# A change to a kernel

A Trainium2 kernel in raw Bass. Each change is traced through the code before it is run; then its result is given, and at the end why.

## The inputs

From the reference program:

~~~python
D_MODEL = 2048
BATCH = 1
SEQ = 512
DEPTH = 1
MIX_W = D_MODEL
POOL_W = MIX_W // 4
POOL_WINDOWS = (2, 4, 8, 16)
POOL_GROUP = POOL_W // len(POOL_WINDOWS)
GLA_W = MIX_W // 4
GLA_HEADS = 4
GLA_DV = GLA_W // GLA_HEADS
GLA_DK = GLA_DV // 2
GLA_RANK = 16
GLA_GATE_NORM = 16.0
GLA_CHUNK = 64
NSA_W = MIX_W // 2
NSA_HEAD_DIM = 64
NSA_HEADS = NSA_W // NSA_HEAD_DIM
NSA_GROUPS = 4
NSA_KV_W = NSA_GROUPS * NSA_HEAD_DIM
CMP_BLOCK = 32
CMP_STRIDE = 16
CMP_HIDDEN = 256
SLC_BLOCK = 64
N_SELECT = 16
WINDOW = 512
NSA_QBLOCK = 32
FORCE_BONUS = 100.0
FFN_HIDDEN = -(-8 * D_MODEL // (3 * 256)) * 256
EPS = 1e-6
IN_SIZES = (
    POOL_W,
    GLA_HEADS * GLA_DK,
    GLA_HEADS * GLA_DK,
    GLA_W,
    GLA_W,
    GLA_RANK,
    NSA_W,
    NSA_KV_W, NSA_KV_W,
    NSA_KV_W, NSA_KV_W,
    NSA_KV_W, NSA_KV_W,
    NSA_HEADS * 3,
)
IN_W = sum(IN_SIZES)
kernel_name = 'hybrid_pool_gla_nsa_block'
_drawn_inputs = setup_inputs
def setup_inputs(seed: int = 0) -> dict:
    key = jax.random.key(seed)
    ks = jax.random.split(key, 20)
    f32 = jnp.float32
    nrm = lambda k, shape, scale: jax.random.normal(k, shape, f32) * scale
    L, D = DEPTH, D_MODEL
    return {
        'x': nrm(ks[0], (BATCH, SEQ, D), 1.0),
        'c': nrm(ks[1], (BATCH, D), 1.0),
        'norm_mix_gain': 1.0 + nrm(ks[2], (L, D), 0.05),
        'norm_ffn_gain': 1.0 + nrm(ks[3], (L, D), 0.05),
        'w_mod': nrm(ks[4], (L, D, 6 * D), 0.5 * D ** -0.5),
        'b_mod': nrm(ks[5], (L, 6 * D), 0.02),
        'w_in': nrm(ks[6], (L, D, IN_W), D ** -0.5),
        'w_out': nrm(ks[7], (L, MIX_W, D), MIX_W ** -0.5),
        'pool_w': nrm(ks[8], (L, len(POOL_WINDOWS), POOL_GROUP, POOL_GROUP), POOL_GROUP ** -0.5),
        'pool_scale': 1.0 + nrm(ks[9], (L, POOL_W), 0.1),
        'gla_w_gk_up': nrm(ks[10], (L, GLA_RANK, GLA_HEADS * GLA_DK), GLA_RANK ** -0.5),
        'gla_b_gk': nrm(ks[11], (L, GLA_HEADS * GLA_DK), 0.02),
        'gla_norm_gain': 1.0 + nrm(ks[12], (L, GLA_DV), 0.05),
        'nsa_q_gain': 1.0 + nrm(ks[13], (L, NSA_HEAD_DIM), 0.05),
        'nsa_k_gain': 1.0 + nrm(ks[14], (L, 3, NSA_HEAD_DIM), 0.05),
        'nsa_cmp_pos': nrm(ks[15], (L, 2, CMP_BLOCK, NSA_HEAD_DIM), 0.02),
        'nsa_cmp_w1': nrm(ks[16], (L, 2, CMP_BLOCK * NSA_HEAD_DIM, CMP_HIDDEN), (CMP_BLOCK * NSA_HEAD_DIM) ** -0.5),
        'nsa_cmp_w2': nrm(ks[17], (L, 2, CMP_HIDDEN, NSA_HEAD_DIM), CMP_HIDDEN ** -0.5),
        'w_ffn_in': nrm(ks[18], (L, D, 2 * FFN_HIDDEN), D ** -0.5),
        'w_ffn_out': nrm(ks[19], (L, FFN_HIDDEN, D), FFN_HIDDEN ** -0.5),
    }
def setup_inputs(seed=0):
    import zlib
    import numpy as np
    out = dict(_drawn_inputs(seed))
    spreads = {}
    factors = {'norm_mix_gain': 4.135,
     'norm_ffn_gain': 3.877,
     'pool_scale': 4.072,
     'gla_w_gk_up': 3.573,
     'gla_b_gk': 38.889,
     'gla_norm_gain': 8.0,
     'nsa_q_gain': 8.0,
     'nsa_k_gain': 8.0,
     'nsa_cmp_pos': 34.26}
    for name, (base, spread) in spreads.items():
        noise = np.random.default_rng([zlib.crc32(name.encode()), seed]).standard_normal(out[name].shape)
        drawn = base * np.exp(spread * noise) if base else spread * noise
        out[name] = jnp.asarray(drawn.astype(out[name].dtype))
    for name, factor in factors.items():
        out[name] = (out[name] * factor).astype(out[name].dtype)
    return out
~~~

## The kernel

This version passes the check below. Parts that the changes do not touch are left out, as marked.

~~~python
from contextlib import ExitStack
import numpy as np
import concourse.bass as bass
from concourse import mybir
P = 128
D = 2048
S = 512
T = S // P
KD = D // P
U = 512
FFN = -(-8 * D // (3 * 256)) * 256
FG = FFN // (4 * P)
H, G, DH = 16, 4, 64
R = H // G
NCMP = 32
CST = 16
LH = 4
LEVELS = (64, 32, 16, 8, 4, 2, 1)
POOL_WINDOWS = (2, 4, 8, 16)
EPS = 1e-6
FAR = 1e30
UNITS_IN = 16 + 4 + 8 * KD
UNITS_OUT = 4 * KD
UNITS_FFN = 2 * KD + 16
UNITS = UNITS_IN + UNITS_OUT + FG * UNITS_FFN
RAW = 8
SPLIT = 4
V_C, V_GMIX, V_GFFN, V_B, V_GKB, V_PSC, V_SLOPE, V_POS, V_END = 0, 16, 32, 48, 144, 146, 150, 166, 198
M_SHA, M_SCA, M_GA, M_SCF, M_SHF, M_GF = 0, 16, 32, 48, 64, 80
R_QG, R_KG, R_GLA, R_END = 0, 64, 256, 384
F32, F32R, U32 = mybir.dt.float32, mybir.dt.float32r, mybir.dt.uint32
ALU = mybir.AluOpType
ACT = mybir.ActivationFunctionType
AX = mybir.AxisListType
class Chain:
    def __init__(self, eng, sem):
        self.eng, self.sem, self.n, self.off = eng, sem, 0, 0
    def __call__(self, ins):
        self.n += 1
        ins.then_inc(self.sem, 1)
        self.eng.wait_ge(self.sem, self.off + self.n)
    def enter(self, i, per):
        self.start, self.per, self.off = self.n, per, i * per
    def leave(self, count):
        assert self.n - self.start == self.per, (self.n - self.start, self.per)
        self.n, self.off = self.start + count * self.per, 0
def layer_kernel(nc, xt, wstream, mstream, vecs, rows, tabs, cmp_tab, up, pool_w, w1, w2, out):
    with ExitStack() as ctx:
        def sem(name):
            return ctx.enter_context(nc.semaphore(name))
        place = [16512]
        def at(name, shape, dt=F32, offset=None):
            size = int(np.prod(shape[1:])) * 4
            if offset is None:
                offset = place[0]
                place[0] += -(-size // 32) * 32
            assert offset + size <= 229344, name
            return nc.alloc_sbuf_tensor_at(name, shape, dt, offset=offset)
# ... lines 59 to 61 left out
        ident = at("ident", [P, P])
        ones = at("ones", [P, P])
# ... lines 64 to 70 left out
        KB = 1024
# ... lines 72 to 141 left out
        pT = at("pT", [P, 2, S])
# ... lines 143 to 162 left out
        ps = ctx.enter_context(nc.psum_tensor("ps", [P, 8, U], F32))
# ... lines 164 to 180 left out
                                                       sem("kd_saved"), sem("o_psum"))
        o_squared, o_copied, g_silu = sem("o_squared"), sem("o_copied"), sem("g_silu")
        pool_pe, pool_act = sem("pool_pe"), sem("pool_act")
        xs_shift, bd_zeroed, c_saved, c_gt, c_hid, c_hsaved, c_out, c_dve, c_act = (
            sem(n) for n in ("xs_shift", "bd_zeroed", "c_saved", "c_gt", "c_hid", "c_hsaved", "c_out", "c_dve", "c_act"))
        qk_var, qk_std, qk_norm = (sem(n) for n in ("qk_var", "qk_std", "qk_norm"))
        n_qk, n_tr, n_hi, n_lo = sem("n_qk"), sem("n_tr"), sem("n_hi"), sem("n_lo")
        kc_hi, kc_lo, k_zeroed, rq_ready, pool_own = (sem(n) for n in (
            "kc_hi", "kc_lo", "k_zeroed", "rq_ready", "pool_own"))
        s_psum, s_saved, p_ready, pt_psum, pt_saved, pt_saved_dve, pv_done = (sem(n) for n in (
            "s_psum", "s_saved", "p_ready", "pt_psum", "pt_saved", "pt_saved_dve", "pv_done"))
        cs_psum, cs_ready, cp_ready, cpt_psum, cpt_saved, cpv_done, o_read, o_saved = (sem(n) for n in (
            "cs_psum", "cs_ready", "cp_ready", "cpt_psum", "cpt_saved", "cpv_done", "o_read", "o_saved"))
        m_psum, m_hi, m_lo, mixed = sem("m_psum"), sem("m_hi"), sem("m_lo"), sem("mixed")
        x1_landed, x1_ready, x1_sq, x1_summed, u_ready, f_var, f_std, f_v, f_hi, f_ready = (sem(n) for n in (
            "x1_landed", "x1_ready", "x1_sq", "x1_summed", "u_ready", "f_var", "f_std", "f_v", "f_hi", "f_ready"))
        gate_done, gate_saved, up_saved, h_hi, h_lo, y_done, y_added = (sem(n) for n in (
            "gate_done", "gate_saved", "up_saved", "h_hi", "h_lo", "y_done", "y_added"))
        stored = sem("stored")
        block = ctx.enter_context(nc.Block())
        U_LG, U_N, U_OUT, U_FFN = 16, 20, UNITS_IN, UNITS_IN + UNITS_OUT
        units = [(g, t, r, b) for g in range(G) for t in range(T) for r in range(R) for b in range(2)]
        NU = len(units)
        PREP_AT = (8, 12, 16, 20, 24, 28)
        t_users = []
        for n in range(NU):
            t_users.append(("unit", n))
            if n // 32 + 1 < G and n % 32 in PREP_AT:
                t_users.append(("prep", 6 * (n // 32 + 1) + PREP_AT.index(n % 32)))
        t_place = {user: i for i, user in enumerate(t_users)}
        def t_bank(user):
            return 3 + t_place[user] % 2
        def on_vector(n):
            return units[n][1] >= 2 and units[n][3] == 1
        vec_saves = [sum(on_vector(i) for i in range(n + 1)) for n in range(NU)]
        act_saves = [n + 1 - vec_saves[n] for n in range(NU)]
        def prep_bank(g, step):
            return (4, 5, 6, 7, 2, 3)[step] if g == 0 else t_bank(("prep", 6 * g + step))
        POOL_ROWS = (3, 5, 2, 0, 3, 5, 4, 0, 3, 5, 4, 2, 4, 5, 3, 0)
        MOD_SUMS_IN = (95, 104, 114, 120)
        MOD_COUNT = (2, 4, 2, 0, 1, 4, 3, 0, 0, 2, 3, 2, 2, 3, 0, 0, 0, 0, 0, 0)
        MOD_WITH = [range(68 + sum(MOD_COUNT[:i]), 68 + sum(MOD_COUNT[:i + 1])) for i in range(20)]
        @block.sync
        def _(sp):
            def load_units(j, slot, wait=True):
                if wait:
                    sp.wait_ge(unit_ready, 2 * j - 6)
                sp.dma_start(raw[:, 2 * slot:2 * slot + 2, :].rearrange("p a b -> p (a b)"),
                             wstream[bass.ds(j * P, P), :]).then_inc(raw_landed[slot], 16)
            def load_mod(m, slot, wait=True, shared=None):
                if wait:
                    sp.wait_ge(mod_used, m - 3)
                    if shared is not None:
                        sp.wait_ge(shared, m - 3)
                sp.dma_start(modw[:, slot, :], mstream[bass.ds(m * P, P), :]).then_inc(mod_landed[slot], 16)
            sp.dma_start(vec[:, :], vecs).then_inc(small_landed, 16)
            sp.dma_start(ident[:, :], tabs[:, 0:P]).then_inc(small_landed, 16)
            sp.dma_start(ones[:, :], tabs[:, P:2 * P]).then_inc(small_landed, 16)
            for n in range(4):
                sp.dma_start(xT[:, 4 * n:4 * n + 4, :].rearrange("p a b -> p (a b)"),
# ... lines 241 to 286 left out
        def _(pool):
            def low_parts(first, stop):
                with pool.Fori(first, stop) as i:
                    for r in range(8):
                        s = r % SPLIT
                        pool.wait_ge(unit_hi, 8 * i + r + 1)
                        nc.gpsimd.tensor_tensor(wlo[:, s, :], raw[:, r, :], whi[:, s, :].bitcast(F32),
                                                ALU.subtract).then_inc(unit_ready, 1)
            TT = nc.gpsimd.tensor_tensor
            def low_part(u):
                pool.wait_ge(unit_hi, u + 1)
                TT(wlo[:, u % SPLIT, :], raw[:, u % 8, :], whi[:, u % SPLIT, :].bitcast(F32),
                   ALU.subtract).then_inc(unit_ready, 1)
            low_parts(0, U_OUT // 8)
            for u in range(U_OUT // 8 * 8, U_OUT):
                low_part(u)
            def gains(g):
                if g:
                    pool.wait_ge(n_tr, 6 * g)
                q_gain = row[:, R_QG:R_QG + DH].unsqueeze(1).to_broadcast([P, T * R, DH])
                for a in range(2):
                    TT(qn[:, :, :, a, :].rearrange("p t r d -> p (t r) d"),
                       q_tok[:, g, :, :].rearrange("p t (r d) -> p (t r) d", d=DH), q_gain, ALU.mult)
                for b in range(2):
                    k_gain = row[:, R_KG + (1 + b) * DH:R_KG + (2 + b) * DH].unsqueeze(1).to_broadcast([P, T, DH])
                    for a in range(2):
                        ins = TT(kn[:, :, (2 * b + a) * DH:(2 * b + a + 1) * DH],
                                 kv_tok[b][:, :, g * DH:(g + 1) * DH], k_gain, ALU.mult)
                ins.then_inc(n_qk, 1)
            own = Chain(pool, pool_own)
            def mod_row(n):
                q, d, e = 12 + n // 16, n % 16 // 2, n % 2
                if e == 0:
                    pool.wait_ge(mod_landed[d % 4], 32 * q + 16 * (d // 4 + 1))
                src = modw[:, d % 4, e * U:(e + 1) * U]
                scal = cact[:, 2 * d + e:2 * d + e + 1].to_broadcast([P, U])
                acc = pmod[q - 12][:, :]
                if d == 0 and e == 0:
                    own(TT(acc, src, scal, ALU.mult))
                    return
                own(TT(src, src, scal, ALU.mult))
                ins = TT(acc, acc, src, ALU.add)
                if e == 0:
                    own(ins)
                else:
                    ins.then_inc(mod_used, 1)
                    pool.wait_ge(mod_used, 8 * q + d + 1)
            def add_branches(tile):
                pool.wait_ge(o_read, tile + 1)
                own(TT(oacc[:, 0, :], oacc[:, 0, :], oacc[:, 1, :], ALU.add))
                TT(q_tok[:, tile // T, tile % T, :], oacc[:, 0, :], oacc[:, 2, :], ALU.add).then_inc(o_saved, 1)
            pool.wait_ge(qk_norm, 2)
            pool.wait_ge(c_gt, 32)
            gains(0)
            for u in range(U_OUT, U_OUT + 4):
                low_part(u)
            gains(1)
            pool.wait_ge(mod_read, 13)
            row_at = 0
            for tile in range(T * G):
                if tile == 2:
                    pool.wait_ge(rq_ready, 1)
                    q_j = q_tok[:, 2:4, :, :].rearrange("p g t (r d) -> p (g t r) d", d=DH)
                    TT(q_j, q_j, rq[:, 1, :].unsqueeze(2).to_broadcast([P, 2 * T * R, DH]), ALU.mult).then_inc(qk_norm, 1)
                    pool.wait_ge(qk_norm, 3)
                if tile in (3, 7):
                    gains(tile // 4 + 2)
                for n in range(row_at, row_at + POOL_ROWS[tile]):
                    mod_row(n)
                row_at += POOL_ROWS[tile]
                add_branches(tile)
            low_parts((U_OUT + 4) // 8, UNITS // 8)
            for u in range(UNITS // 8 * 8, UNITS):
                low_part(u)
        def used(u):
            return u + SPLIT
        @block.tensor
        def _(pe):
            def passes(acc, xa, xb, wa, wb, x_stationary, first, last):
                for n, (xo, wo) in enumerate(((xa, wa), (xb, wa), (xa, wb))):
                    lhs, rhs = (xo, wo) if x_stationary else (wo, xo)
                    ins = nc.tensor.matmul(acc, lhs, rhs, start=first and n == 0, stop=last and n == 2)
                return ins
            def token_block(u0, xH, xL, nk, bank, free, after, shifted):
                for k in range(nk):
                    s = k % SPLIT
                    pe.wait_ge(unit_ready, u0 + (k + 1))
                    for t in range(T):
                        if k == 0:
                            pe.wait_ge(*free(t))
                            if shifted:
                                pe.wait_ge(xs_shift, t + 1)
                        tok = slice(t * P, (t + 1) * P)
                        ins = passes(ps[:, bank + t, :], xH[:, k, tok], xL[:, k, tok], whi[:, s, :], wlo[:, s, :],
                                     True, k == 0, k == nk - 1)
                        if t == T - 1:
                            ins.then_inc(unit_used, 1)
                        elif k == nk - 1:
                            ins.then_inc(tile_done, 1)
                    after(k)
# ... lines 387 to 418 left out
            def sum_squares(k):
                pe.wait_ge(sq_ready, k + 1)
                nc.tensor.matmul(ps[:, 0, :], ones[:, :], xsq[:, k % 2, :], start=k == 0,
                                 stop=k == KD - 1).then_inc(sq_summed, 1)
            def square_pair(d):
                sum_squares(2 * d)
                sum_squares(2 * d + 1)
# ... lines 426 to 430 left out
            def sum_columns(q, bank):
                pe.wait_ge(mod_used, 8 * q + 8)
                pe.wait_ge(mod_read, q + 1)
                for j in range(4):
                    ins = nc.tensor.matmul(ps[:, bank, j:j + 1], macc[:, j * P:(j + 1) * P], ones[:, 0:1],
                                           start=True, stop=True)
                ins.then_inc(mod_summed, 1)
            def sum_pool_columns(bank):
                pe.wait_ge(mod_used, 120)
                for i in range(3):
                    for j in range(4):
                        ins = nc.tensor.matmul(ps[:, bank, 4 * i + j:4 * i + j + 1], pmod[i][:, j * P:(j + 1) * P],
                                               ones[:, 0:1], start=True, stop=True)
                ins.then_inc(mod_summed, 3)
# ... lines 445 to 454 left out
            def gate_inputs():
                pe.wait_ge(gla_const, 16 * 5)
                pe.wait_ge(act_gla, 1)
                pe.wait_ge(proj_saved, 4)
                for f in range(2):
                    ins = nc.tensor.matmul(ps[:, 4 + f, :], upw[0:16, f * P:(f + 1) * P], lgT[0:16, :], start=True,
                                           stop=True)
                ins.then_inc(pe_gla, 1)
                for t in range(T):
                    ins = nc.tensor.transpose(ps[:, 6, t * 64:(t + 1) * 64], lgT[0:64, t * P:(t + 1) * P],
                                              ident[0:64, 0:64])
                ins.then_inc(pe_gla, 1)
# ... lines 467 to 481 left out
            def decayed_keys():
                pe.wait_ge(lev_qk, 8)
                pe.wait_ge(lev_cp, 30)
                for t in range(T):
                    for f in range(2):
                        ins = nc.tensor.transpose(ps[:, 4 + t // 2, (t % 2) * 256 + f * P:(t % 2) * 256 + (f + 1) * P],
                                                  kd[0][:, f, t * P:(t + 1) * P], ident[:, :])
                ins.then_inc(kd_psum, 1)
# ... lines 490 to 528 left out
            def pool_mix(g):
                pe.wait_ge(pool_act, g + 1)
                nc.tensor.matmul(ps[:, 4 + g, :], poolw[:, g * P:(g + 1) * P], poolD[:, g, :],
                                 start=True, stop=True).then_inc(pool_pe, 1)
            def compress(v, i):
                if i == 0:
# ... lines 535 to 546 left out
            def beside(n):
                if n == 0:
                    gate_inputs()
                elif n < 5:
                    level_part(0, n - 1)
                elif 10 <= n < 38:
                    level_part(1 + (n - 10) // 4, (n - 10) % 4)
                elif n == 39:
                    decayed_keys()
                elif 40 <= n < 44:
                    linear_attention(n - 40)
                elif 48 <= n < 52:
                    pool_windows(n - 48)
                elif 52 <= n < 56:
                    pool_mix(n - 52)
                elif 66 <= n < 74:
                    compress(0, 2 * (n - 66))
                elif n == 75:
                    pe.wait_ge(c_hsaved, 1)
                    pe.wait_ge(w2_landed, 16)
                    for m in range(2):
                        ins = nc.tensor.matmul(ps[:, 6, 0:DH], hid[:, m, :], w2s[:, 0, m, :], start=m == 0, stop=m == 1)
                    ins.then_inc(c_out, 1)
                elif n == 78:
                    pe.wait_ge(c_dve, 1)
                    nc.tensor.transpose(ps[:, 7, 0:P], kcn[:, :, :].rearrange("p a b -> p (a b)"),
                                        ident[:, :]).then_inc(c_out, 1)
                elif 79 <= n < 87:
                    compress(1, 2 * (n - 79))
                elif 88 <= n < 92:
                    g = n - 88
                    pe.wait_ge(c_act, g + 1)
                    pe.wait_ge(c_dve, 2)
                    for m in range(2):
                        ins = nc.tensor.matmul(ps[:, 6 + g % 2, 0:DH], hrep[:, m, :], w2s[:, 1, m, :],
                                               start=m == 0, stop=m == 1)
                    ins.then_inc(c_out, 1)
                elif n in MOD_SUMS_IN:
                    if n == MOD_SUMS_IN[0]:
                        pe.wait_ge(c_saved, 1)
                    sum_columns(8 + MOD_SUMS_IN.index(n), 7)
            for i in range(8):
                u0 = U_N + KD * i
                if i == 3:
                    column_block(u0, hmH, hmL, lambda c: (proj_saved, 4 * i + c + 1), lambda k: (hm_ready, KD), 0,
                                 after=lambda k: beside(KD * i + k))
                else:
                    token_block(u0, hmH, hmL, KD, 0, lambda t: (proj_saved, 4 * i + t + 1),
                                after=lambda k: beside(KD * i + k), shifted=i == 4)
            def pt_done(n):
                if on_vector(n):
                    pe.wait_ge(pt_saved_dve, vec_saves[n])
                else:
                    pe.wait_ge(pt_saved, act_saves[n])
            def t_free(user):
                if t_place[user] >= 2:
                    kind, i = t_users[t_place[user] - 2]
                    if kind == "unit":
                        pt_done(i)
                    else:
                        pe.wait_ge(n_lo, i + 1)
            def prep(g, step):
                bank = prep_bank(g, step)
                if step == 0:
                    pe.wait_ge(n_qk, g + 1)
                if g == 0 and step >= 4:
                    pe.wait_ge(proj_saved, 36)
                if g:
                    t_free(("prep", 6 * g + step))
                for i in range(4):
                    if step < 2:
                        src = kn[:, i, step * P:(step + 1) * P]
                    else:
                        src = qn[:, step - 2, i, :, :].rearrange("p a d -> p (a d)")
                    ins = nc.tensor.transpose(ps[:, bank, i * P:(i + 1) * P], src, ident[:, :])
                ins.then_inc(n_tr, 1)
            def scores(n):
                g, t, r, b = units[n]
                if r == 0 and b == 0:
                    pe.wait_ge(n_lo, 6 if g == 0 else 6 * g + t + 3)
                if n < 3:
                    pe.wait_ge(proj_saved, 36)
                    pe.wait_ge(k_zeroed, 1)
                else:
                    pe.wait_ge(s_saved, n - 2)
                w = (S, 3 * P, 3 * P, S)[t]
                q_ = qs[g % 2][:, t, r * P:(r + 1) * P]
                nc.tensor.matmul(ps[:, n % 3, 0:w], q_, kA[g % 2][:, b, 0:w], start=True, stop=False)
                nc.tensor.matmul(ps[:, n % 3, 0:w], q_, kB[g % 2][:, b, 0:w], start=False,
                                 stop=True).then_inc(s_psum, 1)
            def cmp_scores(tile):
                g, t = tile // T, tile % T
                if tile:
                    pe.wait_ge(o_read, tile)
                else:
                    pe.wait_ge(kc_lo, 1)
                key = slice(g * NCMP, (g + 1) * NCMP)
                for r in range(R):
                    q_ = qs[g % 2][:, t, r * P:(r + 1) * P]
                    dst = ps[:, 7, r * NCMP:(r + 1) * NCMP]
                    nc.tensor.matmul(dst, q_, kcA[:, key], start=True, stop=False)
                    ins = nc.tensor.matmul(dst, q_, kcB[:, key], start=False, stop=True)
                ins.then_inc(cs_psum, 1)
            def cmp_transpose(tile):
                pe.wait_ge(cp_ready, tile + 1)
                nc.tensor.transpose(ps[:, 7, P:2 * P], pc[:, :], ident[:, :]).then_inc(cpt_psum, 1)
            def cmp_values(tile):
                pe.wait_ge(cpt_saved, tile + 1)
                nc.tensor.matmul(ps[:, 7, 256:512], pcT[:, :], bd[:, tile // T, :], start=True,
                                 stop=True).then_inc(cpv_done, 1)
            def transposes(n):
                t = units[n][1]
                pe.wait_ge(p_ready, n + 1)
                t_free(("unit", n))
                for c in range(t + 1):
                    ins = nc.tensor.transpose(ps[:, t_bank(("unit", n)), c * P:(c + 1) * P],
                                              pbuf[:, n % 2, c * P:(c + 1) * P], ident[:, :])
                ins.then_inc(pt_psum, 1)
            def values(n):
                g, t, r, b = units[n]
                pt_done(n)
                if r == 0 and b == 0 and T * g + t >= 2:
                    pe.wait_ge(o_read, T * g + t - 1)
                for c in range(t + 1):
                    v_b = kv_tok[b][:, c, G * DH + g * DH:G * DH + (g + 1) * DH]
                    ins = nc.tensor.matmul(ps[:, 5 + t % 2, b * 256 + r * DH:b * 256 + (r + 1) * DH],
                                           pT[:, n % 2, c * P:(c + 1) * P], v_b, start=c == 0, stop=c == t)
                ins.then_inc(pv_done, 1)
            pe.wait_ge(c_saved, 1)
            for step in range(6):
# ... lines 677 to 679 left out
            for n in range(NU + 4):
                tile, m = n // 8, n % 32
                if n + 3 < NU:
                    scores(n + 3)
                if n < NU:
                    transposes(n)
                if 1 <= n <= NU:
                    values(n - 1)
                if n % 8 == 6 and n < NU:
                    cmp_scores(tile)
                if n % 8 == 1 and tile:
                    cmp_transpose(tile - 1)
                if n % 8 == 2 and tile:
                    cmp_values(tile - 1)
                if n // 32 + 1 < G and m in PREP_AT:
                    prep(n // 32 + 1, PREP_AT.index(m))
            pe.wait_ge(o_saved, 16)
            for k in range(4, KD):
                if k >= 8:
                    pe.wait_ge(m_lo, k - 3)
                for t in range(T):
                    if k < 8:
                        src = v_tok[:, t, (k - 4) * P:(k - 3) * P]
                    else:
                        src = q_tok[:, (k - 8) // 2, t, k % 2 * P:(k % 2 + 1) * P]
                    ins = nc.tensor.transpose(ps[:, 4 + k % 4, t * P:(t + 1) * P], src, ident[:, :])
                ins.then_inc(m_psum, 1)
            def weight_unit(u, s, bank, kq, xH, xL, nk, ready=None):
                pe.wait_ge(unit_ready, u + 1)
                for kk in range(4):
                    k = 4 * kq + kk
                    if ready is not None:
                        pe.wait_ge(*ready(k))
                    col = slice(kk * P, (kk + 1) * P)
                    ins = passes(ps[:, bank, :], xH[:, k, :], xL[:, k, :], whi[:, s, col], wlo[:, s, col],
                                 False, k == 0, k == nk - 1)
                ins.then_inc(unit_used, 1)
            def norm_sum(c):
                pe.wait_ge(x1_sq, c + 1)
                nc.tensor.matmul(ps[:, 7, :], ones[:, :], x1sq[:, c % 2, :], start=c == 0,
                                 stop=c == KD - 1).then_inc(x1_summed, 1)
            for c in range(KD):
# ... lines 722 to 734 left out
            def hf_ready(k):
                return f_ready, k + 1
# ... lines 737 to 747 left out
            def gate_tile(u, n, p):
                pe.wait_ge(gate_saved, n - 1)
                for kq in range(4):
                    weight_unit(u + kq, kq, 2 * (p % 2), kq, hfH, hfL, KD)
            def up_tile(u, n, p):
                pe.wait_ge(up_saved, n - 1)
                for kq in range(4):
                    weight_unit(u + kq, kq, 2 * (p % 2) + 1, kq, hfH, hfL, KD)
            def down_tiles(u, g):
                for d in range(KD):
                    pe.wait_ge(y_added, 16 * g + d + 1)
                    weight_unit(u + d, d % 4, 4 + d % 4, 0, huH, huL, 4,
                                (lambda k: (h_lo, 4 * g + (k + 1))) if d == 0 else None)
            with pe.Fori(0, FG - 1) as j:
                base = U_FFN + 32 + UNITS_FFN * j
                gate_tile(base, 4 * j + 4, 0)
                down_tiles(base + 4, j)
                up_tile(base + 20, 4 * j + 4, 0)
                for p in range(1, 4):
                    gate_tile(base + 24 + 8 * (p - 1), 4 * j + (4 + p), p)
                    up_tile(base + 28 + 8 * (p - 1), 4 * j + (4 + p), p)
            down_tiles(UNITS - 16, FG - 1)
        @block.scalar
        def _(act):
            A = nc.scalar.activation
            def split(rounds, first, stop):
                for k in range(first, stop):
                    if k % 2 == 0:
                        act.wait_ge(raw_landed[k % 8 // 2], 16 * rounds + 16 * (k // 8 + 1))
                    act.wait_ge(unit_used, 8 * rounds + (k + 1))
                    A(whi[:, k % SPLIT, :], raw[:, k % 8, :], ACT.Copy).then_inc(unit_hi, 1)
# ... lines 779 to 812 left out
            def high(u):
                if u % 2 == 0:
                    act.wait_ge(raw_landed[u % 8 // 2], 16 * (u // 8 + 1))
                act.wait_ge(unit_used, u + 1)
                A(whi[:, u % SPLIT, :], raw[:, u % 8, :], ACT.Copy).then_inc(unit_hi, 1)
# ... lines 818 to 833 left out
            def compress_hidden(v):
                act.wait_ge(c_hid, v + 1)
                for m in range(2):
                    ins = A(hid[:, m, :], ps[:, 4 + m, 0:P], ACT.Silu)
                ins.then_inc(c_hsaved, 1)
            def repeat_hidden(g):
                for r in range(R):
                    ins = A(hrep[:, :, r * 32:(r + 1) * 32], hid[:, :, g * 32:(g + 1) * 32], ACT.Copy)
                ins.then_inc(c_act, 1)
# ... lines 843 to 931 left out
            def prep_high(g, step):
                act.wait_ge(n_tr, 6 * g + step + 1)
                if step == 0 and g >= 2:
                    act.wait_ge(s_psum, 32 * (g - 1))
                    act.wait_ge(cs_psum, T * (g - 1))
                dst = kA[g % 2][:, step, :] if step < 2 else qs[g % 2][:, step - 2, :]
                A(dst, ps[:, prep_bank(g, step), :], ACT.Copy).then_inc(n_hi, 1)
            def exps(n):
                g, t, r, b = units[n]
                w = (t + 1) * P
                act.wait_ge(s_saved, n + 1)
                if n >= 2:
                    act.wait_ge(pt_psum, n - 1)
                A(pbuf[:, n % 2, 0:w], sbuf[:, n % 4, 0:w], ACT.Exp, bias=mneg[:, n % 32:n % 32 + 1], scale=-1.0,
                  accum_out=den[:, t, r, 1 + b:2 + b]).then_inc(p_ready, 1)
            def save_pt(n):
                w = (units[n][1] + 1) * P
                act.wait_ge(pt_psum, n + 1)
                if n >= 2:
                    act.wait_ge(pv_done, n - 1)
                A(pT[:, n % 2, 0:w], ps[:, t_bank(("unit", n)), 0:w], ACT.Copy).then_inc(pt_saved, 1)
            for step in range(6):
                prep_high(0, step)
            A(kcA[:, :], kcT[:, :], ACT.Copy).then_inc(kc_hi, 1)
            exps(0)
            for n in range(NU + 3):
                tile, m = n // 8, n % 32
                if n + 1 < NU:
                    exps(n + 1)
                if n < NU and not on_vector(n):
                    save_pt(n)
                if n % 8 == 0 and tile:
                    act.wait_ge(cs_ready, tile)
                    A(pc[:, :], sc[:, :], ACT.Exp, scale=-1.0).then_inc(cp_ready, 1)
                if n % 8 == 1 and tile:
                    act.wait_ge(cpt_psum, tile)
                    A(pcT[:, :], ps[:, 7, P:2 * P], ACT.Copy).then_inc(cpt_saved, 1)
                if n // 32 + 1 < G and m in PREP_AT:
                    prep_high(n // 32 + 1, PREP_AT.index(m))
                if n == 16:
                    act.wait_ge(qk_var, 3)
                    A(rq[:, 1, :], rq[:, 1, :], ACT.Sqrt).then_inc(qk_std, 1)
            act.wait_ge(o_saved, 16)
            for k in range(KD):
# ... lines 976 to 985 left out
            def square(c):
                act.wait_ge(x1_ready, c + 1)
                if c >= 2:
                    act.wait_ge(x1_summed, c - 1)
                A(x1sq[:, c % 2, :], x1T[:, c, :], ACT.Square).then_inc(x1_sq, 1)
# ... lines 991 to 998 left out
            def hf_high(k):
                act.wait_ge(f_v, k + 1)
                A(hfH[:, k, :], uT[:, k, :], ACT.Identity,
                  bias=modc[:, M_SHF + k:M_SHF + k + 1]).then_inc(f_hi, 1)
            FIRST = (U_FFN + 4) // 8
            def gate_act(n, b):
                act.wait_ge(gate_saved, n)
                act.wait_ge(up_saved, n - 1)
                A(gsil[:, b % 2, :], ps[:, 2 * (b % 2), :], ACT.Silu).then_inc(gate_saved, 1)
            def h_high(n, b):
                act.wait_ge(up_saved, n + 1)
                A(huH[:, b, :], hfull[:, b % 2, :], ACT.Copy).then_inc(h_hi, 1)
            for k in range(4):
# ... lines 1012 to 1021 left out
            split(FIRST, 21, 23)
            act.wait_ge(up_saved, 1)
            A(gsil[:, 0, :], ps[:, 4, :], ACT.Silu).then_inc(gate_saved, 1)
            h_high(1, 1)
            split(FIRST, 23, 25)
            h_high(2, 2)
            split(FIRST, 25, 28)
            act.wait_ge(up_saved, 2)
            A(gsil[:, 1, :], ps[:, 6, :], ACT.Silu).then_inc(gate_saved, 1)
            split(FIRST, 28, 32)
# ... lines 1032 to 1045 left out
        def _(dve):
            own = Chain(dve, dve_own)
            V = nc.vector
# ... lines 1049 to 1065 left out
            def add_mod(q):
                for d in range(8):
                    mod_step(q, d, 0)
                    mod_step(q, d, 1)
# ... lines 1070 to 1117 left out
            def finish_mod(q, bank):
                dve.wait_ge(mod_summed, q + 1)
                V.tensor_tensor(modc[:, bass.ds(32 + 4 * (q - 8), 4)], ps[:, bank, 0:4],
                                vec[:, bass.ds(V_B + 32 + 4 * (q - 8), 4)], ALU.add).then_inc(mod_read, 1)
                dve.wait_ge(mod_read, q + 2)
# ... lines 1123 to 1150 left out
            def halves(a, hs):
                return a.rearrange("p f s -> p (f s)").rearrange("p (n a s) -> p n a s", a=2, s=hs)
            def decay(l):
                hs = LEVELS[l - 1]
                e = halves(ee[l % 2][:, :, :], hs)
                b = bc.rearrange("p (n a s) -> p n a s", a=2, s=hs)
                ref = b[:, :, 0, hs - 1:hs].to_broadcast([P, S // hs, hs])
                if l >= 3:
                    dve.wait_ge(lev_qk, l - 2)
                V.tensor_tensor(e[:, :, 0, :], ref, b[:, :, 0, :], ALU.subtract)
                V.tensor_tensor(e[:, :, 1, :], b[:, :, 1, :], ref, ALU.subtract).then_inc(lev_e, 1)
            def weigh(l):
                hs = LEVELS[l - 1]
                dve.wait_ge(lev_exp, l)
                if l >= 3:
                    dve.wait_ge(lev_att, 4 * (l - 2) + 4)
                e = halves(ee[l % 2][:, :, :], hs)
                qv, kv = halves(qkT[:, 0:2, :], hs), halves(qkT[:, 2:4, :], hs)
                qo, ko = halves(qd[l % 2][:, :, :], hs), halves(kd[l % 2][:, :, :], hs)
                V.tensor_tensor(ko[:, :, 0, :], kv[:, :, 0, :], e[:, :, 0, :], ALU.mult)
                V.tensor_tensor(qo[:, :, 1, :], qv[:, :, 1, :], e[:, :, 1, :], ALU.mult).then_inc(lev_qk, 1)
            def copies(l):
                for t in range(T):
                    dve.wait_ge(lev_att, 4 * l + t + 1)
                    mask = gmask[:, l:l + 1, :].bitcast(U32).to_broadcast([P, LH, P])
                    src = ps[:, 4 + t, :].rearrange("p (h i) -> p h i", h=LH)
                    if l:
                        dve.wait_ge(lev_cp, 4 * l - 4 + t + 1)
                    V.copy_predicated(att[:, t * LH:(t + 1) * LH, :], mask, src).then_inc(lev_cp, 1)
# ... lines 1180 to 1293 left out
            def square_queries(half):
                q_h = q_tok[:, 2:4, 2 * half:2 * half + 2, :]
                own(V.tensor_tensor(nsq2[:, :, :, :], q_h, q_h, ALU.mult))
                dst = rq[:, 1, :].rearrange("p (g t r) -> p g t r", g=2, t=T)[:, :, 2 * half:2 * half + 2, :]
                own(V.tensor_reduce(dst.rearrange("p g t r -> p g (t r)"),
                                    nsq2[:, :, :, :].rearrange("p g t (r d) -> p g (t r) d", d=DH), AX.X, ALU.add))
                if half:
                    V.tensor_scalar(rq[:, 1, :], rq[:, 1, :], 1.0 / DH, EPS, ALU.mult, ALU.add).then_inc(qk_var, 1)
            def invert_queries():
                dve.wait_ge(qk_std, 3)
                own(V.reciprocal(rq[:, 1, :], rq[:, 1, :]))
                V.tensor_scalar(rq[:, 1, :], rq[:, 1, :], -DH ** -0.5, None, ALU.mult).then_inc(rq_ready, 1)
            def prep_low(g, step):
                bank = prep_bank(g, step)
                dve.wait_ge(n_hi, 6 * g + step + 1)
                if step < 2:
                    V.tensor_tensor(kB[g % 2][0:64, step, :], ps[0:64, bank, :],
                                    kA[g % 2][0:64, step, :].bitcast(F32), ALU.subtract).then_inc(n_lo, 1)
                else:
                    low = qs[g % 2][64:128, step - 2, :]
                    V.tensor_tensor(low, ps[64:128, bank, :], low.bitcast(F32), ALU.subtract).then_inc(n_lo, 1)
            def bias(g, r):
                own(V.tensor_scalar(biasT[:, r, :], dist[:, :], vec[:, V_SLOPE + g * R + r:V_SLOPE + g * R + r + 1],
                                    None, ALU.mult))
            def cmp_soft(tile):
                g, t = tile // T, tile % T
                dve.wait_ge(nsa_const, 16)
                dve.wait_ge(cs_psum, tile + 1)
                if tile:
                    dve.wait_ge(cp_ready, tile)
                own(V.tensor_tensor(sc[:, :], ps[:, 7, 0:R * NCMP], cmpb[:, t, g * R * NCMP:(g + 1) * R * NCMP], ALU.add))
                s3 = sc[:, :].rearrange("p (r n) -> p r n", r=R)
                own(V.tensor_reduce(mc[:, :], s3, AX.X, ALU.min))
                own(V.tensor_scalar(mc[:, :], mc[:, :], 1e-6 * FAR, None, ALU.min))
                V.tensor_tensor(s3, s3, mc[:, :].unsqueeze(2).to_broadcast([P, R, NCMP]),
                                ALU.subtract).then_inc(cs_ready, 1)
            def cmp_sum(tile):
                t = tile % T
                dve.wait_ge(cp_ready, tile + 1)
                own(V.tensor_reduce(den[:, t, :, 0], pc[:, :].rearrange("p (r n) -> p r n", r=R), AX.X, ALU.add))
                own(V.tensor_scalar(den[:, t, :, 0], den[:, t, :, 0], 1e-30, None, ALU.max))
            def combine(tile):
                g, t = tile // T, tile % T
                dve.wait_ge(p_ready, 8 * (tile + 1))
                own(V.reciprocal(coef[:, t, :, :], den[:, t, :, :]))
                gt_t = gN[:, t, 16 + g * 12:28 + g * 12].rearrange("p (r b) -> p r b", b=3)
                own(V.tensor_tensor(coef[:, t, :, :], coef[:, t, :, :], gt_t, ALU.mult))
                dve.wait_ge(pv_done, 8 * (tile + 1))
                dve.wait_ge(cpv_done, tile + 1)
                if tile:
                    dve.wait_ge(o_saved, tile)
                for b in range(3):
                    src = ps[:, 7, 256:512] if b == 0 else ps[:, 5 + t % 2, (b - 1) * 256:b * 256]
                    ins = V.tensor_tensor(oacc[:, b, :].rearrange("p (r d) -> p r d", r=R),
                                          src.rearrange("p (r d) -> p r d", r=R),
                                          coef[:, t, :, b:b + 1].to_broadcast([P, R, DH]), ALU.mult)
                ins.then_inc(o_read, 1)
# ... lines 1351 to 1354 left out
            for step in range(6):
                prep_low(0, step)
            V.memset(mc[:, :], 0.0).then_inc(k_zeroed, 1)
            dve.wait_ge(dist_landed, 16)
# ... lines 1359 to 1363 left out
            def reduce_scores(n):
                g, t, r, b = units[n]
                m, w = n % 32, (t + 1) * P
                dve.wait_ge(s_psum, n + 1)
                if n >= 4:
                    dve.wait_ge(p_ready, n - 3)
                dve.sem_inc(dve_steps, 1)
                V.tensor_tensor_reduce(out=sbuf[:, n % 4, 0:w], in0=ps[:, n % 3, 0:w], in1=biasT[:, r, S - w:S],
                                       scale=1.0, scalar=3e38, op0=ALU.add, op1=ALU.min,
                                       accum_out=mneg[:, m:m + 1]).then_inc(s_saved, 1)
            def save_pt(n):
                w = (units[n][1] + 1) * P
                dve.wait_ge(pt_psum, n + 1)
                if n >= 2:
                    dve.wait_ge(pv_done, n - 1)
                V.tensor_copy(pT[:, n % 2, 0:w], ps[:, t_bank(("unit", n)), 0:w]).then_inc(pt_saved_dve, 1)
            for n in range(NU + 7):
                tile, m = n // 8, n % 32
                if n < NU:
                    reduce_scores(n)
                if 0 <= n - 4 < NU and on_vector(n - 4):
                    save_pt(n - 4)
                if 0 <= n - 5 < NU - 32 and (n - 5) % 32 in PREP_AT:
                    prep_low((n - 5) // 32 + 1, PREP_AT.index((n - 5) % 32))
                if n % 8 == 2 and tile:
                    cmp_soft(tile - 1)
                if n % 8 == 5 and tile:
                    cmp_sum(tile - 1)
                if n % 8 == 6 and tile:
                    combine(tile - 1)
                if n // 32 + 1 < G and m >= 26:
                    r, b = units[n][2:]
                    if b == 0 or r == R - 1:
                        dve.wait_ge(s_saved, n + b)
                        bias(n // 32 + 1, r - 1 + b)
                if n in (10, 13):
                    square_queries((n - 10) // 3)
                if n == 18:
                    invert_queries()
            dve.wait_ge(mod_used, 120)
            for k in range(KD):
                dve.wait_ge(m_hi, k + 1)
                src = poolT[:, k, :] if k < 4 else ps[:, 4 + k % 4, :]
                V.tensor_tensor(mixL[:, k, :], src, mixH[:, k, :].bitcast(F32), ALU.subtract).then_inc(m_lo, 1)
            def finish_pool_mod(bank):
                dve.wait_ge(mod_summed, 15)
                V.tensor_tensor(modc[:, 48:60], ps[:, bank, 0:12], vec[:, V_B + 48:V_B + 60], ALU.add).then_inc(mod_read, 3)
                dve.wait_ge(mod_read, 16)
            dve.wait_ge(x1_landed, 16 * 4)
            for c in range(KD):
# ... lines 1414 to 1418 left out
                for n in range(4 * c, 4 * c + 4):
                    if n % 8 == 0 and n:
                        finish_mod(14 + n // 8, 6)
                    if n == 8:
# ... lines 1423 to 1429 left out
            def hf_value(k):
                V.scalar_tensor_tensor(out=uT[:, k, :], in0=x1T[:, k, :], scalar=acol[:, k:k + 1], in1=ps[:, 7, :],
                                       op0=ALU.mult, op1=ALU.mult).then_inc(f_v, 1)
# ... lines 1433 to 1444 left out
            def hidden(n, b, bank):
                dve.wait_ge(gate_saved, n + 1)
                V.tensor_tensor(hfull[:, b % 2, :], gsil[:, b % 2, :], ps[:, bank, :], ALU.mult).then_inc(up_saved, 1)
            def hidden_low(n, b):
                dve.wait_ge(up_saved, n + 1)
                dve.wait_ge(h_hi, n + 1)
                V.tensor_tensor(huL[:, b, :], hfull[:, b % 2, :], huH[:, b, :].bitcast(F32),
                                ALU.subtract).then_inc(h_lo, 1)
# ... lines 1453 to 1460 left out
            def add_down(g, used_at):
                for d in range(KD):
                    dve.wait_ge(unit_used, used_at + (d + 1))
                    dve.wait_ge(y_added, 16 * g + (d + 4))
                    V.scalar_tensor_tensor(out=x1T[:, d, :], in0=ps[:, 4 + d % 4, :],
                                           scalar=modc[:, M_GF + d:M_GF + d + 1], in1=x1T[:, d, :],
                                           op0=ALU.mult, op1=ALU.add).then_inc(y_added, 1)
# ... lines 1468 to 1498 left out
    units = np.zeros((UNITS, P, U), np.float32)
    def k_tiles(w):
        return w.reshape(-1, P, w.shape[1])
# ... lines 1502 to 1509 left out
    def column_tile(w, c):
        tile = w[:, c * P:(c + 1) * P]
        return tile.reshape(-1, 4, P, P).transpose(0, 2, 1, 3).reshape(-1, P, U)
    gate = [column_tile(w_f, c) for c in range(4 * FG)]
    up = [column_tile(w_f, 4 * FG + c) for c in range(4 * FG)]
    def down(g):
        return np.concatenate([column_tile(w_y[4 * P * g:4 * P * (g + 1)], d) for d in range(KD)])
# ... lines 1517 to 1530 left out
    def cols(v):
        return v.reshape(-1, P).T
# ... lines 1533 to 1545 left out
def kernel(**inputs):
    import concourse.bacc as bacc
    from concourse.bass_utils import run_bass_kernel_spmd
    arrays = {n: np.ascontiguousarray(v) for n, v in lay_out({k: np.asarray(v) for k, v in inputs.items()}).items()}
    nc = bacc.Bacc("TRN2", target_bir_lowering=False, num_devices=1)
    args = {n: nc.dram_tensor("in_" + n, v.shape, mybir.dt.from_np(v.dtype), kind="ExternalInput").ap()
            for n, v in arrays.items()}
    y = nc.dram_tensor("out_y", (D, S), F32, kind="ExternalOutput").ap()
    layer_kernel(nc, out=y, **args)
    r = run_bass_kernel_spmd(nc, [{"in_" + n: v for n, v in arrays.items()}], core_ids=[0])
    return r.results[0]["out_y"].T.reshape(1, S, D)
~~~

## The check

Each version is built for the chip and then run in the instruction-level simulator with its race detector on. The run must end, and the outputs must be finite and agree with the reference within bounds. A version can fail by a data race, a semaphore race, a deadlock, NaN or inf, wrong values, a read of memory that it has not written, or a refusal by the build. The simulator fills memory that was never written with NaN and refuses most reads of bytes that still belong to an earlier tile.

## Change 1, to the kernel above

~~~diff
--- before.py
+++ after.py
@@ -187,8 +187,8 @@
         n_qk, n_tr, n_hi, n_lo = sem("n_qk"), sem("n_tr"), sem("n_hi"), sem("n_lo")
         kc_hi, kc_lo, k_zeroed, rq_ready, pool_own = (sem(n) for n in (
             "kc_hi", "kc_lo", "k_zeroed", "rq_ready", "pool_own"))
-        s_psum, s_saved, p_ready, pt_psum, pt_saved, pt_saved_dve, pv_done = (sem(n) for n in (
-            "s_psum", "s_saved", "p_ready", "pt_psum", "pt_saved", "pt_saved_dve", "pv_done"))
+        s_psum, s_saved, p_ready, pt_psum, pt_saved, pv_done = (sem(n) for n in (
+            "s_psum", "s_saved", "p_ready", "pt_psum", "pt_saved", "pv_done"))
         cs_psum, cs_ready, cp_ready, cpt_psum, cpt_saved, cpv_done, o_read, o_saved = (sem(n) for n in (
             "cs_psum", "cs_ready", "cp_ready", "cpt_psum", "cpt_saved", "cpv_done", "o_read", "o_saved"))
         m_psum, m_hi, m_lo, mixed = sem("m_psum"), sem("m_hi"), sem("m_lo"), sem("mixed")
@@ -210,13 +210,8 @@
         t_place = {user: i for i, user in enumerate(t_users)}
         def t_bank(user):
             return 3 + t_place[user] % 2
-        def on_vector(n):
-            return units[n][1] >= 2 and units[n][3] == 1
-        vec_saves = [sum(on_vector(i) for i in range(n + 1)) for n in range(NU)]
-        act_saves = [n + 1 - vec_saves[n] for n in range(NU)]
         def prep_bank(g, step):
             return (4, 5, 6, 7, 2, 3)[step] if g == 0 else t_bank(("prep", 6 * g + step))
-        POOL_ROWS = (3, 5, 2, 0, 3, 5, 4, 0, 3, 5, 4, 2, 4, 5, 3, 0)
         MOD_SUMS_IN = (95, 104, 114, 120)
         MOD_COUNT = (2, 4, 2, 0, 1, 4, 3, 0, 0, 2, 3, 2, 2, 3, 0, 0, 0, 0, 0, 0)
         MOD_WITH = [range(68 + sum(MOD_COUNT[:i]), 68 + sum(MOD_COUNT[:i + 1])) for i in range(20)]
@@ -342,18 +337,16 @@
                 low_part(u)
             gains(1)
             pool.wait_ge(mod_read, 13)
-            row_at = 0
             for tile in range(T * G):
-                if tile == 2:
+                if tile == 3:
                     pool.wait_ge(rq_ready, 1)
                     q_j = q_tok[:, 2:4, :, :].rearrange("p g t (r d) -> p (g t r) d", d=DH)
                     TT(q_j, q_j, rq[:, 1, :].unsqueeze(2).to_broadcast([P, 2 * T * R, DH]), ALU.mult).then_inc(qk_norm, 1)
                     pool.wait_ge(qk_norm, 3)
-                if tile in (3, 7):
-                    gains(tile // 4 + 2)
-                for n in range(row_at, row_at + POOL_ROWS[tile]):
+                if tile in (4, 8):
+                    gains(tile // 4 + 1)
+                for n in range(3 * tile, 3 * tile + 3):
                     mod_row(n)
-                row_at += POOL_ROWS[tile]
                 add_branches(tile)
             low_parts((U_OUT + 4) // 8, UNITS // 8)
             for u in range(UNITS // 8 * 8, UNITS):
@@ -593,18 +586,10 @@
                 else:
                     token_block(u0, hmH, hmL, KD, 0, lambda t: (proj_saved, 4 * i + t + 1),
                                 after=lambda k: beside(KD * i + k), shifted=i == 4)
-            def pt_done(n):
-                if on_vector(n):
-                    pe.wait_ge(pt_saved_dve, vec_saves[n])
-                else:
-                    pe.wait_ge(pt_saved, act_saves[n])
             def t_free(user):
                 if t_place[user] >= 2:
                     kind, i = t_users[t_place[user] - 2]
-                    if kind == "unit":
-                        pt_done(i)
-                    else:
-                        pe.wait_ge(n_lo, i + 1)
+                    pe.wait_ge(pt_saved if kind == "unit" else n_lo, i + 1)
             def prep(g, step):
                 bank = prep_bank(g, step)
                 if step == 0:
@@ -664,7 +649,7 @@
                 ins.then_inc(pt_psum, 1)
             def values(n):
                 g, t, r, b = units[n]
-                pt_done(n)
+                pe.wait_ge(pt_saved, n + 1)
                 if r == 0 and b == 0 and T * g + t >= 2:
                     pe.wait_ge(o_read, T * g + t - 1)
                 for c in range(t + 1):
@@ -689,7 +674,7 @@
                     cmp_scores(tile)
                 if n % 8 == 1 and tile:
                     cmp_transpose(tile - 1)
-                if n % 8 == 2 and tile:
+                if n % 8 == 3 and tile:
                     cmp_values(tile - 1)
                 if n // 32 + 1 < G and m in PREP_AT:
                     prep(n // 32 + 1, PREP_AT.index(m))
@@ -761,6 +746,8 @@
             with pe.Fori(0, FG - 1) as j:
                 base = U_FFN + 32 + UNITS_FFN * j
                 gate_tile(base, 4 * j + 4, 0)
+                pe.wait_ge(up_saved, 4 * j + 3)
+                nc.tensor.matmul(ps[:, 1, 0:P], ident[:, :], ones[:, :], start=True, stop=True)
                 down_tiles(base + 4, j)
                 up_tile(base + 20, 4 * j + 4, 0)
                 for p in range(1, 4):
@@ -958,12 +945,12 @@
                 tile, m = n // 8, n % 32
                 if n + 1 < NU:
                     exps(n + 1)
-                if n < NU and not on_vector(n):
-                    save_pt(n)
                 if n % 8 == 0 and tile:
                     act.wait_ge(cs_ready, tile)
                     A(pc[:, :], sc[:, :], ACT.Exp, scale=-1.0).then_inc(cp_ready, 1)
-                if n % 8 == 1 and tile:
+                if n < NU:
+                    save_pt(n)
+                if n % 8 == 2 and tile:
                     act.wait_ge(cpt_psum, tile)
                     A(pcT[:, :], ps[:, 7, P:2 * P], ACT.Copy).then_inc(cpt_saved, 1)
                 if n // 32 + 1 < G and m in PREP_AT:
@@ -1371,23 +1358,13 @@
                 V.tensor_tensor_reduce(out=sbuf[:, n % 4, 0:w], in0=ps[:, n % 3, 0:w], in1=biasT[:, r, S - w:S],
                                        scale=1.0, scalar=3e38, op0=ALU.add, op1=ALU.min,
                                        accum_out=mneg[:, m:m + 1]).then_inc(s_saved, 1)
-            def save_pt(n):
-                w = (units[n][1] + 1) * P
-                dve.wait_ge(pt_psum, n + 1)
-                if n >= 2:
-                    dve.wait_ge(pv_done, n - 1)
-                V.tensor_copy(pT[:, n % 2, 0:w], ps[:, t_bank(("unit", n)), 0:w]).then_inc(pt_saved_dve, 1)
             for n in range(NU + 7):
                 tile, m = n // 8, n % 32
                 if n < NU:
                     reduce_scores(n)
-                if 0 <= n - 4 < NU and on_vector(n - 4):
-                    save_pt(n - 4)
-                if 0 <= n - 5 < NU - 32 and (n - 5) % 32 in PREP_AT:
-                    prep_low((n - 5) // 32 + 1, PREP_AT.index((n - 5) % 32))
-                if n % 8 == 2 and tile:
+                if n % 8 == 0 and tile:
                     cmp_soft(tile - 1)
-                if n % 8 == 5 and tile:
+                if n % 8 == 3 and tile:
                     cmp_sum(tile - 1)
                 if n % 8 == 6 and tile:
                     combine(tile - 1)
@@ -1396,6 +1373,8 @@
                     if b == 0 or r == R - 1:
                         dve.wait_ge(s_saved, n + b)
                         bias(n // 32 + 1, r - 1 + b)
+                if n // 32 + 1 < G and m - 2 in PREP_AT:
+                    prep_low(n // 32 + 1, PREP_AT.index(m - 2))
                 if n in (10, 13):
                     square_queries((n - 10) // 3)
                 if n == 18:
~~~

### Trace

1. The hunks, in order.
 - `pt_saved_dve` is dropped from the semaphores.
 - `on_vector`, `vec_saves`, `act_saves` and `POOL_ROWS` are dropped.
 - Pool: the `rq` scaling moves from tile 2 to 3. `gains(2)` and `gains(3)` move from tiles 3 and 7 to 4 and 8. `mod_row` runs 3 rows a tile.
 - PE: `pt_done` goes, and `t_free` and `values` wait on `pt_saved` directly. `cmp_values` moves from n%8==2 to 3.
 - PE FFN loop: a wait on `up_saved` and a matmul of `ident` by `ones` into bank 1, columns 0:128.
 - ACT: `save_pt` runs for every unit, after the `pc` exp. The `pcT` copy moves from n%8==1 to 2.
 - DVE: `save_pt` goes. `cmp_soft` moves from n%8==2 to 0 and `cmp_sum` from 5 to 3. `prep_low` moves from five steps after its prep to two, at the end of the step.

2. Do the `pt_saved` counts fit? ACT now runs `save_pt(n)` for n=0..127, each with one increment, so save n brings the count to n+1. `values(n)` waits n+1 and `t_free` waits i+1 for a unit. For a prep it waits `n_lo` i+1 with i=6g+step, as before. The printed lines keep no use of `pt_saved_dve`, `vec_saves`, `act_saves` or `on_vector`. The counts match.

3. Is `pT` safe with one writer? `save_pt(n)` waits `pv_done` n-1, so `values(n-2)` has read slot n%2. PE issues `values(n-2)` at trip n-1, and it needs `pt_saved` n-1, from ACT trip n-2. No cycle.

4. Does a prep in banks 3/4 lock the three engines? Take n'=12, g=1, step 1. The users run unit 11, unit 12, prep, unit 13, unit 14.
 - PE prep waits for unit 11's save (ACT trip 11).
 - ACT trip 12 runs `exps(13)`, which needs `s_saved` 14 (DVE trip 13). Then come `save_pt(12)` and `prep_high`.
 - PE `transposes(14)` waits for this prep's `n_lo`, from DVE trip 14.
 - DVE trip 14 needs `s_psum` 15 (PE trip 11) and `p_ready` 11. It then runs `combine(0)`, then `prep_low`.
 
 `combine(0)` waits `p_ready` 8, `pv_done` 8 (PE trip 8) and `cpv_done` 1 (PE trip 11). None needs PE trip 14. With n'=8 the DVE trip is 10, which has no compressed step. With n'=28 the trip is 30: `combine(2)` needs `cpv_done` 3 from PE trip 27, and `bias` waits `s_saved` 30, already reached by the engine's own trips. The chain runs forward.

5. Are the preps all covered? `m - 2 in PREP_AT` gives m=10,14,...,30, all below 32, for groups 1 to 3: 18 calls in step order. Scores of unit 32 (PE trip 29) wait `n_lo` 9, which is group 1 step 2, prep at 16 and low at 18. `prep_low` waits `n_hi`, so ACT has finished reading the bank before DVE reads it, and the next user waits `n_lo`: no collision there.

6. The compressed branch for tile k now has these trips: PE scores 8k+6, DVE soft 8k+8, ACT exp 8k+8, PE transpose 8k+9, ACT `pcT` 8k+10, PE values 8k+11, DVE sum 8k+11, combine 8k+14.
 - ACT trip 8 runs `exps(9)` (`s_saved` 10, DVE trip 9), then waits `cs_ready` 1 (DVE trip 8, which waits `cs_psum` 1 from PE trip 6).
 - `cmp_scores(k)` waits `o_read` k from DVE trip 8k+6. There `reduce_scores(8k+6)` precedes `combine`, so the `p_ready` that PE needs for its transposes at that trip can arrive.
 - No cycle appears.

7. Do the last trips still run? PE's range is 132, and `cmp_values(15)` is at 131. ACT's range is 131, and `pcT` is at 130. DVE's range is 135, with soft at 128, sum at 131 and combine at 134. Each just fits; nothing is lost.

8. Is bank 7 accessed by two engines at once? The Trainium skill's PSUM page makes simultaneous access to one bank and quadrant by two engines an error. DVE's read of 0:128 ends before `cs_ready`. The transpose waits `cp_ready`, which follows `cs_ready`. ACT's read comes after `cpt_psum`, and `cmp_values` waits `cpt_saved`. `combine` waits `cpv_done`, and the next `cmp_scores` waits `o_read`. Every handover has a semaphore.

9. Buffers of that branch. `sc` is rewritten only after `cp_ready` k. `pc` is rewritten by ACT at 8k+16 after `cs_ready` k+2, which DVE signals after `cmp_sum(k)`, whose ops are waited through `own`. `pcT` is rewritten after `cpt_psum`, on a PE transpose issued after `cmp_values` of the previous tile; the skill says matmuls complete in program order. `den[...,0]` is written by sum before combine in DVE order with waits.

10. Pool order. `rq_ready` comes from DVE trip 18, and Pool tile 3 follows `o_read` 3 from trip 30. The scaling writes groups 2 and 3 of `q_tok`. `gains(2)` at tile 4 reads group 2 after `qk_norm` 3. It waits `n_tr` 12 (PE trip 28), so `kn` and `qn` are free. It starts after `o_read` 4 (DVE trip 38), and PE needs `n_qk` 3 at trip 40. Trip 38 needs `pv_done` 32 (PE 32), `cpv_done` 4 (PE 35), and `o_saved` 3 from Pool tile 2. So PE 40 waits only on earlier work. `gains(3)`: DVE 70 against PE 72, with `n_tr` 18 from PE 60. The first `add_branches` on group 2 is tile 8, which overwrites what `gains(2)` read long before. It closes on Pool's own waits in between: those of `own` in `mod_row` and `add_branches` are on later Pool instructions and so cover the reads of `gains(2)`.

11. `mod_row` counts: the old tuple sums to 48 and 3*16=48. Rows run 0..47 without a gap, and e==0 still precedes e==1 across tile borders (tile 0 ends at d=1,e=0; tile 1 begins d=1,e=1). `mod_used` reaches 120 after row 47 in tile 15. DVE and PE ask for 120 after their attention loops. The feeding loads on SP are partly left out. The cumulative count differs from the old one by at most three rows, and what else SP waits for between those loads is not printed.

12. The new matmul. Operands: F32 `ident` and `ones`, both SBUF [128,128], both loaded at the start; output 128 columns in one bank; legal. Is bank 1 live? It holds the up tile of p=0 or p=2. At j the last one is tile 4j+2 from the previous trip; for j=0 it is an earlier prologue tile. `up_tile(base + 20, 4 * j + 4, 0)` waits `up_saved` 4j+3 for the same bank, and the new wait has the same value: 3 at j=0, 7 at j=1, and so on. The DVE read of that bank has therefore ended. `gate_tile` writes bank 0 and the down tiles 4 to 7.

13. Does its result leak? The next bank 1 write is the first pass of `up_tile` with `start=True` over all 512 columns, in order on PE, which overwrites. Nobody reads between, since `hidden(4j+4)` follows the up tile. No semaphore is incremented, so no count shifts.

14. Can the earlier wait lock? `down_tiles(j)` already requires `h_lo` 4j+1 to 4j+4, which requires `up_saved` 4j+4. The new wait for 4j+3 just before it is weaker, and `hidden(4j+2)` depends only on tiles issued earlier.

15. Weighing: no fault is found in the printed lines. The riskiest new access is the write to bank 1 in the FFN loop, closed by `pe.wait_ge(up_saved, 4 * j + 3)`. The residue is the unprinted SP load order beside the new row schedule and the unprinted placement of SBUF over `ident`. The rest computes the real result. The forecast is that the version passes.

Verdict before the run: it passes the check (chance of passing: 90 in 100).

### Result

The version passed the check. It also gave the right result on a Trainium2 chip.

## Why change 1 passed

A near version deadlocked:

~~~text
DeadlockException: Deadlock detected!
simulate(): machine quiescent with 32 timeline(s) still parked — deadlock:
  core 0 I-11295: parked on SemWait { wait: SyncWait { sync_type: semaphore, id: 171, ant_name: Some("n_hi"), wait_mode: sem_ge_imm, wait_value: Some(10), wait_reg: None }, receive_overhead_ns: 7 }
  core 0 I-13032: parked on SemWait { wait: SyncWait { sync_type: semaphore, id: 127, ant_name: Some("mod_used"), wait_mode: sem_ge_reg, wait_value: None, wait_reg: Some("SP_tmp_405") }, receive_overhead_ns: 0 }
[cut]
~~~

From that version to this one (the hunks that bear on the fault; 3 others are left out):

~~~diff
--- before.py
+++ after.py
@@ -211,8 +211,4 @@
         def t_bank(user):
             return 3 + t_place[user] % 2
-        def on_vector(n):
-            return units[n][1] >= 2 and units[n][3] == 1
-        vec_saves = [sum(on_vector(i) for i in range(n + 1)) for n in range(NU)]
-        act_saves = [n + 1 - vec_saves[n] for n in range(NU)]
         def prep_bank(g, step):
             return (4, 5, 6, 7, 2, 3)[step] if g == 0 else t_bank(("prep", 6 * g + step))
@@ -591,16 +587,8 @@
                     token_block(u0, hmH, hmL, KD, 0, lambda t: (proj_saved, 4 * i + t + 1),
                                 after=lambda k: beside(KD * i + k), shifted=i == 4)
-            def pt_done(n):
-                if on_vector(n):
-                    pe.wait_ge(pt_saved_dve, vec_saves[n])
-                else:
-                    pe.wait_ge(pt_saved, act_saves[n])
             def t_free(user):
                 if t_place[user] >= 2:
                     kind, i = t_users[t_place[user] - 2]
-                    if kind == "unit":
-                        pt_done(i)
-                    else:
-                        pe.wait_ge(n_lo, i + 1)
+                    pe.wait_ge(pt_saved if kind == "unit" else n_lo, i + 1)
             def prep(g, step):
                 bank = prep_bank(g, step)
@@ -959,5 +949,5 @@
                     act.wait_ge(cs_ready, tile)
                     A(pc[:, :], sc[:, :], ACT.Exp, scale=-1.0).then_inc(cp_ready, 1)
-                if n < NU and not on_vector(n):
+                if n < NU:
                     save_pt(n)
                 if n % 8 == 2 and tile:
@@ -1369,16 +1359,8 @@
                                        scale=1.0, scalar=3e38, op0=ALU.add, op1=ALU.min,
                                        accum_out=mneg[:, m:m + 1]).then_inc(s_saved, 1)
-            def save_pt(n):
-                w = (units[n][1] + 1) * P
-                dve.wait_ge(pt_psum, n + 1)
-                if n >= 2:
-                    dve.wait_ge(pv_done, n - 1)
-                V.tensor_copy(pT[:, n % 2, 0:w], ps[:, t_bank(("unit", n)), 0:w]).then_inc(pt_saved_dve, 1)
             for n in range(NU + 7):
                 tile, m = n // 8, n % 32
                 if n < NU:
                     reduce_scores(n)
-                if 0 <= n - 4 < NU and on_vector(n - 4):
-                    save_pt(n - 4)
                 if n % 8 == 0 and tile:
                     cmp_soft(tile - 1)
~~~

The tightest spot is `prep_low`, now run by DVE two trips after its prep. For g=1, step 3 the prep is at n=20. The places run unit 19, unit 20, prep, so `t_free` makes PE wait for unit 19's save; `values(19)`, earlier in the same PE trip, already waits for it. Unit 19 has t=2, b=1. Here ACT saves it at its trip 19 under `if n < NU:`, and PE waits `pt_saved` 20. The transposes, `prep_high` and DVE's wait at trip 22 can all follow.

In the near version `on_vector(19)` is true, and DVE saves unit 19 at trip 23 (`save_pt(n - 4)`). At trip 22 DVE reaches `prep_low(1, 3)`, which waits `n_hi` 6+3+1 = 10. That needs ACT's `prep_high`, hence PE's prep, hence the save DVE has not reached. The message shows a park on `n_hi` 10. It names no engine, but the only printed wait on `n_hi` is DVE's, in `prep_low`. The SP park on `mod_used` is likely a consequence. The earlier preps at 12 and 16 wait for units 11 and 15, with t=1, saved by ACT.

The original kernel ran this `prep_low` at trip 25, after the save at 23. The rule comes from the code: each engine runs its waits in program order, so a wait must not need that engine's own later instruction. The version also ran right on a chip.

The trace in hindsight. The forecast was right. Step 4 decided it, with step 2's count of one ACT save per unit: prep, `n_lo` and save were followed through all three engines. It worked n'=12 in full and 8 and 28 briefly. The trip that separates the near version, n'=20 with unit 19, was not worked, though the same chain closes it. Step 15 ranked the bank 1 write as riskiest; steps 12 to 14 close it correctly. Step 11 rested on left-out SP loads and on the unprinted call site of `sum_pool_columns`, step 12 on the left-out FFN prologue for j=0, and step 15 on unprinted SBUF placement; the result shows no failure from these.

To carry over. When an engine's wait on a shared rotating bank moves earlier, find the bank's previous user and check that its release is not a later instruction of that same engine, testing every prep position and not only the first.
